# A change to a kernel

A Trainium2 kernel in raw Bass. Each change is traced through the code before it is run; then its result is given, and at the end why.

## The inputs

From the reference program:

~~~python
D_MODEL = 1024
BATCH = 1
SEQ = 512
DEPTH = 2
PLE_DIM = 256
EPS = 1e-6
BLOCK = 128
SB_HEADS = 8
SB_DIM = 64
SB_WIDTH = SB_HEADS * SB_DIM
HG_HEADS = 4
HG_DK = 128
HG_DV = 128
HG_QK = HG_HEADS * HG_DK
HG_V = HG_HEADS * HG_DV
HG_CHUNK = 64
AB_SPLITS = [SB_WIDTH] * 3 + [HG_QK] * 2 + [HG_V] * 2
AB_IN = sum(AB_SPLITS)
AB_OUT = SB_WIDTH + HG_V
SW_HEADS = 16
SW_KV_HEADS = 4
SW_DIM = 64
SW_GROUP = SW_HEADS // SW_KV_HEADS
WINDOW = 128
C_IN = (SW_HEADS + 2 * SW_KV_HEADS) * SW_DIM
C_OUT = SW_HEADS * SW_DIM
N_BUCKETS = 32
MAX_DISTANCE = 128
D_FF = 2816
CONV_W = 3
N_EVEN = (DEPTH + 1) // 2
N_ODD = DEPTH // 2
DEPTH_2 = 1
CHUNK = 64
Q_BLOCK = 128
DIFF_HEADS = 8
DIFF_DH = 64
DIFF_W = DIFF_HEADS * 2 * DIFF_DH
CH_HEADS = 8
CH_DH = 64
CH_W = CH_HEADS * CH_DH
CH_LEFT = 8
REL_CLIP = 128
PEER_HEADS = 8
PEER_NKEYS = 128
PEER_NEXP = PEER_NKEYS * PEER_NKEYS
PEER_DKEY = 128
PEER_TOPK = 16
PEER_BLOCK = 128
IN_COLS = sum(IN_SIZES)
_drawn_inputs = setup_inputs
def setup_inputs(seed=0):
    out = dict(first_inputs(seed))
    for name, value in second_inputs(seed + 1).items():
        if name != "x":
            out[name + "_2"] = value
    return out
def setup_inputs(seed=0):
    import zlib
    import numpy as np
    out = dict(_drawn_inputs(seed))
    spreads = {}
    factors = {'mix_norm': 3.307,
     'hg_out_norm': 5.742,
     'q_norm': 8.0,
     'k_norm': 8.0,
     'sinks': 8.0,
     'ffn_norm': 3.113,
     'ffn_conv_b': 3.078,
     'ple_norm': 8.0,
     'norm1_w_2': 6.333,
     'b_gate_2': 8.0,
     'diff_lq1_2': 8.0,
     'diff_lk1_2': 5.402,
     'diff_lq2_2': 4.599,
     'diff_lk2_2': 3.41,
     'diff_subln_w_2': 8.0,
     'chunk_rel_bias_2': 8.0,
     'norm2_w_2': 8.0,
     'peer_wq_2': 6.434,
     'peer_keys_2': 6.447,
     'peer_u_2': 7.09,
     'peer_v_2': 6.433,
     'final_norm_w_2': 2.782}
    for name, (base, spread) in spreads.items():
        noise = np.random.default_rng([zlib.crc32(name.encode()), seed]).standard_normal(out[name].shape)
        drawn = base * np.exp(spread * noise) if base else spread * noise
        out[name] = __import__('jax').numpy.asarray(drawn.astype(out[name].dtype))
    for name, factor in factors.items():
        out[name] = (out[name] * factor).astype(out[name].dtype)
    return out
~~~

## The kernel

This version passes the check below. Parts that the changes do not touch are left out, as marked.

~~~python
import math
from contextlib import ExitStack, contextmanager
import numpy as np
import concourse.bass as bass
import concourse.mybir as mybir
F32 = mybir.dt.float32
F32R = mybir.dt.float32r
U32 = mybir.dt.uint32
I32 = mybir.dt.int32
ACT = mybir.ActivationFunctionType
ALU = mybir.AluOpType
AX = mybir.AxisListType
P = 128
TOKENS = 512
BLOCKS = TOKENS // P
DENSE_BLOCKS = BLOCKS - 1
DENSE = DENSE_BLOCKS * P
D_MODEL = 1024
D_TILES = D_MODEL // P
# ... lines 20 to 36 left out
PEER_HEADS, PEER_KEYS, TOPK = 8, 128, 16
# ... lines 38 to 47 left out
    at, out = 0, {}
# ... lines 49 to 60 left out
    row, col = np.arange(P)[:, None], np.arange(P)[None, :]
# ... lines 62 to 89 left out
    def __init__(self, memory, tiles, low=None):
        self.memory, self.tiles = memory, tiles
# ... lines 92 to 96 left out
    def high(self, n):
        return cut(self.memory, n * TOKENS, TOKENS)
    def low(self, n):
        return cut(self.low_memory, n * TOKENS, TOKENS)
    def __call__(self, n):
        return self.high(n), self.low(n)
def cut(ap, start, size):
    return ap[:, bass.ds(start, size)]
# ... lines 105 to 114 left out
KB = 1024
X_AT = 14 * KB
B_AT = X_AT + 32 * KB
HN_AT = B_AT + 56 * KB
SMALL_AT = HN_AT + 32 * KB
def split_product(k, out, left, right, start, stop):
    for n, (a, b) in enumerate(((0, 0), (1, 0), (0, 1))):
        last = k.nc.tensor.matmul(out, left[a], right[b], start=start and n == 0, stop=stop and n == 2,
                                  skip_group_check=True)
        if n == 0:
            begun = last
    return begun, last
class Core:
    def __init__(self, nc, ctx, dram):
        self.nc, self.ctx, self.dram = nc, ctx, dram
# ... lines 130 to 132 left out
        self.ring = ctx.enter_context(nc.sbuf_tensor("weights_split", [P, RING * 2 * SLOT], F32R))
        self.arena = nc.sbuf_base
        assert self.arena % 32 == 0
        self.pointer, self.named = SMALL_AT + 512, 0
        self.consts, self.columns = self.take(CONST_N), self.take(COLUMN_N)
        assert self.arena + self.pointer <= nc.sbuf_usable_end
        self.banks = ctx.enter_context(nc.psum_tensor("banks", [P, 8, 512], F32))
        self.raw_in = [self.sem(f"weights_raw_in_{i}") for i in range(RING)]
        self.high_made = self.sem("weights_high_made")
# ... lines 142 to 146 left out
        self.freed = {"vector": self.sem("dense_freed_vector"), "scalar": self.sem("dense_freed_scalar")}
        self.x_high, self.x_low, self.squared, self.summed, self.inverted = (
            self.sem(s) for s in ("operand_high", "operand_low", "squared", "squares_summed", "norm_inverted"))
# ... lines 150 to 152 left out
        self.pointer = 0
    def sbuf(self, name, shape):
        return self.ctx.enter_context(self.nc.sbuf_tensor(name, shape, F32))
    @contextmanager
    def scope(self, at=None):
        before = self.pointer
        if at is not None:
            self.pointer = at
        yield
        self.pointer = before
    def take(self, columns, dtype=F32):
        self.named += 1
        at = self.arena + self.pointer
        self.pointer += (4 * columns + 31) // 32 * 32
        return self.nc.alloc_sbuf_tensor_at(f"memory_{self.named}", [P, columns], dtype, offset=at)[:, :]
# ... lines 168 to 170 left out
        before = self.counts.get(name, 0)
        self.counts[name] = before + count
        return before
    def sem(self, name):
        if self.period is None:
            return self.ctx.enter_context(self.nc.semaphore(name))
        self.period_sems.append(self.period.enter_context(self.nc.semaphore(name)))
        return self.period_sems[-1]
    def lasting(self, name):
        if name not in self.kept:
            self.kept[name] = self.ctx.enter_context(self.nc.semaphore(name))
        return self.kept[name]
# ... lines 183 to 186 left out
        stages, before = [], []
# ... lines 188 to 195 left out
        for period, _ in before:
# ... lines 197 to 208 left out
        at, width = CONST_AT[name]
        return self.consts[:, at:at + width]
    def column(self, name, index=None):
        at, width = COLUMN_AT[name]
# ... lines 213 to 216 left out
        at = place * 2 * SLOT + n * P
# ... lines 218 to 241 left out
        self.memory = k.banks[:, index, :]
        self.before = k.users.get(index)
# ... lines 244 to 252 left out
    def await_filled(self, eng):
        eng.wait_ge(self.k.filled, self.fill)
    def await_read(self, eng):
        eng.wait_ge(*self.free)
class Held:
    def __init__(self, k, index, free):
        self.memory, self.before, self.free = k.banks[:, index, :], k.users.get(index), free
        k.users[index] = self
    def await_free(self, pe):
        if self.before is not None:
            pe.wait_ge(*self.before.free)
class Operand(Split):
    def __init__(self, k, memory, tiles, low=None):
# ... lines 266 to 276 left out
    for kk in range(ktiles):
        if awaited:
            operand.await_tile(pe, kk)
        begun, last = split_product(k, bank.memory, weight(k, pe, first + kk), operand(kk), kk == 0, kk == ktiles - 1)
# ... lines 281 to 284 left out
    def __init__(self, k, gain, memory, common, by_token=False):
        self.k, self.gain, self.memory, self.by_token = k, gain, memory, by_token
        self.squares, self.total, self.deviation = common.work[0:2], common.work[2], common.work[3]
        self.rstd, self.token_deviation, self.token_rstd = common.rstd, common.token_deviation, common.token_rstd
# ... lines 289 to 296 left out
        self.ready = k.reserve("inverted", 2 if self.by_token else 1) + 1
# ... lines 298 to 300 left out
        k.nc.scalar.activation(self.out.high(n), h, ACT.Copy, scale=k.column(self.gain, n)).then_inc(k.x_high, 1)
# ... lines 302 to 331 left out
        k.nc.scalar.activation(self.deviation, self.sum_bank.memory, ACT.Sqrt, bias=k.const("eps"),
                               scale=1.0 / D_MODEL).then_inc(k.freed["scalar"], 1)
# ... lines 334 to 347 left out
        self.work = [k.take(512) for _ in range(4)]
        self.rstd = k.take(512)
        self.embedding = k.take(PLE_TILES * 512)
        with k.scope(at=SMALL_AT):
# ... lines 352 to 360 left out
    with k.scope(at=B_AT):
        squares, spare = [k.take(512) for _ in range(D_TILES)], k.take(8)
# ... lines 363 to 388 left out
def normed_heads(k, normed, tiles, evacuate, parts, width, value_of, meet=False):
# ... lines 390 to 459 left out
    high_made = act_in.made_before
    taps, bias = f"conv{layer}", f"conv_b{layer}"
    first = k.take_tiles(2 * FF_TILES * D_TILES)
    scaled, tapped, convolved, silu_done, multiplied = (
        k.lasting("ffn_" + s) for s in ("scaled", "tapped", "convolved", "silu", "multiplied"))
# ... lines 465 to 505 left out
        def low(s):
            gate, up = banks[s]
            dve.wait_ge(k.x_high, high_made + s + 1)
            v.tensor_tensor(act_in.low(s), up.memory, act_in.high(s).bitcast(F32), ALU.subtract).then_inc(k.x_low, 1)
# ... lines 510 to 533 left out
        def high(s):
            act.wait_ge(multiplied, pairs_before + s + 1)
            a.activation(act_in.high(s), banks[s][1].memory, ACT.Copy).then_inc(k.x_high, 1)
# ... lines 537 to 548 left out
    scaled, gated, mixed = (k.lasting("ple_" + s) for s in ("scaled", "gated", "mixed"))
    before = layer * D_TILES
# ... lines 551 to 614 left out
        with k.scope(at=X_AT + 16 * KB):
# ... lines 616 to 619 left out
        self.bank = Bank(self.k, "vector")
# ... lines 621 to 657 left out
def opening_layer(k, common, hn, after_norm):
    LEVELS, PERIOD, STICK_AT, LAST = 7, 8, 9, 40
# ... lines 660 to 665 left out
    rows = BiasRows(k)
    def units(count, dtype=F32):
        return [k.take(512, dtype) for _ in range(count)]
    with k.scope(at=X_AT):
        values_b, values_a = units(BLOCKS), units(BLOCKS)
        part, softplus, behind_0, behind_1, odd_queries = (k.take(n) for n in (1280, 1280, 256, 128, 512))
    with k.scope(at=B_AT):
        queries_a, keys_a, queries_b, keep, decay, forget = (units(4) for _ in range(6))
        k_turned, to_end, from_start, states = units(4)
    gathered, gated, squares, silu_gate = k_turned, to_end, from_start, decay
    difference, scores = forget[0:2], forget[2:4]
    q_part, k_part = common.work[0:2], common.work[2:4]
    with k.scope(at=B_AT):
        stick_high, head_low, head_high, stick_low = (units(4, F32R) for _ in range(4))
    masks, weights = common.embedding, part
    with k.scope(at=SMALL_AT + 64):
        columns = Columns(k, 40)
    zero, one, inverse, share, lower, rest, chunk_decay, sums, factor = (columns(4) for _ in range(9))
    class Mixed(Operand):
        def high(self, n):
            return (stick_high if n % 2 else head_high)[n // 2]
        def low(self, n):
            return (stick_low if n % 2 else head_low)[n // 2]
# ... lines 689 to 695 left out
    (scored, absolute, exp_neg, log1p, summed, exponents, weighted, applied, half_high, half_low) = (
        k.sem("stick_" + s) for s in ("scored", "absolute", "exp_neg", "log1p", "softplus", "exponents", "weights",
                                      "applied", "half_high", "half_low"))
# ... lines 699 to 702 left out
    made = [Bank(k, "vector") for _ in range(3)]
# ... lines 704 to 753 left out
        at = BAND_AT[j]
# ... lines 755 to 765 left out
        mm = k.nc.tensor.matmul
# ... lines 767 to 919 left out
        work = products()
# ... lines 921 to 943 left out
        for _ in work:
# ... lines 945 to 1265 left out
        self.memory, self.at = k.take(count), 0
# ... lines 1267 to 1269 left out
def window_layer(k, common, normed, after_norm):
    STEPS, LAST, PAIRS, BAND = 32, 35, SW_HEADS // 2, 2 * P + 1
    with k.scope(at=X_AT):
        key_pairs = k.take(SW_KV * 512)
        normed_q = [k.take(512) for _ in range(2)]
        raw_q, squares, deviation = k.take(512), k.take(512), k.take(512)
        turned = [k.take(512) for _ in range(3)]
    with k.scope(at=0):
        probs = [k.take(2 * BAND) for _ in range(3)]
    with k.scope(at=B_AT):
# ... lines 1280 to 1282 left out
    with k.scope(at=B_AT):
# ... lines 1284 to 1286 left out
    with k.scope(at=SMALL_AT + 64):
        columns = Columns(k, 12)
    shift, total, inverse = (columns(4) for _ in range(3))
    (keys_made, keys_copied, q_made, small_made, scored, biased, exped, evened,
     turned_up, copied, attended, squared, rooted, inverted) = (
# ... lines 1292 to 1297 left out
    made, sums, value_banks = [Bank(k, "vector")], [], []
# ... lines 1299 to 1316 left out
    score_banks = [Held(k, 2 + f, (biased, 2 * STEPS - 1 + f)) for f in range(2)]
# ... lines 1318 to 1336 left out
        mm = k.nc.tensor.matmul
# ... lines 1338 to 1448 left out
        work = products()
# ... lines 1450 to 1464 left out
        for _ in work:
# ... lines 1466 to 1510 left out
        order = [("late", 0, 0), ("query", 2, 0), ("query", 2, 1), ("late", 0, 1)]
# ... lines 1512 to 1518 left out
        def low(i):
            dve.wait_ge(k.x_high, mixed.made_before + i + 1)
            v.tensor_tensor(mixed.low(i), out_banks[i % 2].memory, mixed.high(i).bitcast(F32),
                            ALU.subtract).then_inc(k.x_low, 1)
# ... lines 1523 to 1603 left out
        def high(i):
            act.wait_ge(attended, 4 * i + 4)
            a.activation(mixed.high(i), out_banks[i % 2].memory, ACT.Copy).then_inc(k.x_high, 1)
# ... lines 1607 to 1643 left out
def branches(k, common, normed, after_norm):
    DIFF_STEPS, STEPS, LAST = 32, 48, 53
    with k.scope(at=X_AT):
# ... lines 1647 to 1652 left out
        gathered = [k.take(512) for _ in range(2)]
        third_turned = k.take(512)
    with k.scope(at=X_AT):
# ... lines 1656 to 1660 left out
    with k.scope(at=gate_at):
        merged_high = k.take(8 * 512, F32R)
    with k.scope(at=low_at):
        merged = Operand(k, merged_high, 8, k.take(8 * 512, F32R))
    with k.scope(at=SMALL_AT + 64):
        columns = Columns(k, 67)
    even, odd = common.work[0:3], [common.work[3], odd_buffer]
    turned = [cut(common.embedding, n * 512, 512) for n in range(2)] + [third_turned]
    bias = [cut(table, 1024 + n * 512, 512) for n in range(2)]
    shift, total, inverse, ratio, squares_sum, spread, factor, minus = (
        columns(n) for n in (4, 16, 8, 2, 8, 8, 8, 5))
# ... lines 1672 to 1709 left out
    score_banks = [Held(k, 2 + f, (biased, 2 * STEPS - 1 + f)) for f in range(2)]
# ... lines 1711 to 1841 left out
    def vector(dve):
# ... lines 1843 to 1866 left out
        def biased_scores(t, f):
# ... lines 1868 to 1872 left out
            v.tensor_tensor_reduce(out=buffer(t, f), in0=score_banks[f].memory[:, 0:(t % 4 + 1) * P], in1=bias_of(t, f),
                                   scale=1.0, scalar=3e38, op0=ALU.add, op1=ALU.min,
# ... lines 1875 to 1885 left out
        def evacuate_dense(n):
            out, scale = dense_place(n)
# ... lines 1888 to 1901 left out
        def gather(group):
            bank = out_banks[group % 2].memory
            if group < 8:
# ... lines 1905 to 1908 left out
                parts, by = 4, factor[:, at]
            else:
# ... lines 1911 to 1913 left out
                parts, by = 8, inverse
# ... lines 1915 to 1919 left out
        def low(group):
            operand, n = (out_d, group) if group < 8 else (out_c, group - 8)
            dve.wait_ge(k.x_high, operand.made_before + n + 1)
            v.scalar_tensor_tensor(out=operand.low(n), in0=turn_banks[turn_uses[group] % 2].memory,
                                   scalar=k.column("subln", 0) if group < 8 else 1.0, in1=operand.high(n).bitcast(F32),
                                   op0=ALU.mult, op1=ALU.subtract).then_inc(k.x_low, 1)
# ... lines 1926 to 1973 left out
    def scalar(act):
        a = k.nc.scalar
        def make_bias(head):
            if head >= 2:
                act.wait_ge(biased, 8 * (head - 1))
            a.activation(bias[head % 2], k.const("distance"), ACT.Copy,
                         scale=cut(k.const("slopes"), head, 1)).then_inc(bias_made, 1)
# ... lines 1981 to 2006 left out
        def high(group):
            operand, n = (out_d, group) if group < 8 else (out_c, group - 8)
            act.wait_ge(turned_up, turn_uses[group] + 1)
            a.activation(operand.high(n), turn_banks[turn_uses[group] % 2].memory, ACT.Copy,
                         scale=k.column("subln", 0) if group < 8 else 1.0).then_inc(k.x_high, 1)
# ... lines 2012 to 2055 left out
    return [Stage(whole, vector, scalar, meet=False)]
def expert_layer(k, common, normed):
    SLOTS, UNITS = PEER_KEYS // 2, 2 * PEER_KEYS
    BATCH, DEPTH, PORTION, GROUP, GROUPS_KEPT = 4, 4, 32, 4, 3
# ... lines 2060 to 2074 stand in the diff
            if unit <= u1:
                return c0 + (c1 - c0) * (unit - u0) // (u1 - u0)
        return marks[-1][1]
    def share(total, n, count):
        return range(n * total // count, (n + 1) * total // count)
    with k.scope(at=HN_AT):
        hn = Operand(k, k.take(2 * D_TILES * TOKENS, F32R), D_TILES)
# ... lines 2082 to 2085 left out
    with k.scope(at=B_AT):
        queries = k.take(D_TILES * TOKENS)
        turned = k.take(3 * DENSE)
# ... lines 2089 to 2091 left out
        picked, pick, shifted, exped_s = (k.take(PEER_HEADS * TOPK) for _ in range(4))
        row_col, row_col_f, chosen = k.take(2 * P), k.take(2 * P), k.take(3 * P)
        match = k.take(PEER_HEADS * TOPK * TOPK)
        total, inverse = k.take(8), k.take(8)
# ... lines 2096 to 2102 stand in the diff
        assert k.pointer <= HN_AT
    with k.scope(at=X_AT):
        gates, kept = [k.take(GROUP * DENSE) for _ in range(2)], [k.take(GROUP * DENSE) for _ in range(2)]
        assert k.pointer <= B_AT
    with k.scope(at=scratch_at):
        gates.append(k.take(GROUP * DENSE))
        kept.append(k.take(GROUP * DENSE))
        assert k.pointer <= scratch_at + 16 * KB
# ... lines 2111 to 2151 stand in the diff
    results_out = [k.lasting(f"experts_results_out_{n}") for n in range(2)]
    row_in = [k.lasting(f"experts_row_in_{n}") for n in range(len(gathered))]
    query_first = k.take_tiles(8 * D_TILES)
    query_banks = []
    for n in range(D_TILES):
        query_banks.append(Bank(k, "vector"))
        if n == 0:
# ... lines 2159 to 2167 stand in the diff
    tokens = k.banks[:, 6:8, :].rearrange("p b n -> p (b n)")
    out_banks = [Held(k, n, None) for n in range(2 * DENSE_BLOCKS)]
    matrix_after = {n: list(share(batches, n - MATRIX_FIRST, MATRIX_COUNT))
                    for n in range(MATRIX_FIRST, MATRIX_FIRST + MATRIX_COUNT)}
# ... lines 2172 to 2176 left out
    def halves(unit):
        place, half = unit_place(unit)[0], unit % 2 * D_MODEL
        raw = cut(k.raw, place * SLOT + half, D_MODEL)
        high = cut(k.ring, place * 2 * SLOT + half, D_MODEL)
        low = cut(k.ring, (place * 2 + 1) * SLOT + half, D_MODEL)
# ... lines 2182 to 2190 left out
    def tensor(pe):
        mm = k.nc.tensor.matmul
        def score(r, s):
            if r == 0 and s == 0:
                pe.wait_ge(keys_in, 16)
                query_banks[-1].await_read(pe)
                for bank in score_banks:
                    bank.await_free(pe)
            else:
                pe.wait_ge(copied, 4 * r + 2 * s)
            if s == 0 and r >= 3:
                pe.wait_ge(emptied, 3 * (r - 2))
            b = ORDER[r]
# ... lines 2204 to 2210 stand in the diff
            for bank in token_banks:
                bank.await_free(pe)
            for n in range(D_TILES):
                last = mm(tokens[:, n * P:(n + 1) * P], cut(k.h, n * TOKENS + DENSE, P), k.const("ident"), start=True,
                          stop=True, skip_group_check=True)
            last.then_inc(residual_turned, 1)
        def turn_tokens():
# ... lines 2218 to 2224 stand in the diff
            bank = hidden_banks[n]
            bank.await_free(pe)
            unit_begins(pe, n)
# ... lines 2228 to 2236 stand in the diff
        def turn_choices(r):
            pe.wait_ge(copied, 4 * min(r + 2, BLOCKS))
            pe.wait_ge(chosen_ready, r + 1)
            if r >= 2:
                pe.wait_ge(emptied, 3 * (r - 1))
            for n in range(3):
                last = k.nc.tensor.transpose(score_banks[0].memory[:, n * P:(n + 1) * P], chosen[:, n * P:(n + 1) * P],
# ... lines 2244 to 2259 stand in the diff
            accumulate(k, pe, query_banks[n], query_first + n * D_TILES, normed.out, D_TILES, n == 0)
            if n == 0:
                normed.tensor_sums(pe)
        score(0, 0)
# ... lines 2264 to 2276 left out
        for b in range(DENSE_BLOCKS):
            for half in range(2):
                bank = out_banks[2 * b + half]
                bank.await_free(pe)
                for n in range(4):
                    mm(bank.memory[:, n * P:(n + 1) * P],
                       cut(k.h, (4 * half + n) * TOKENS + b * P, P), k.const("ident"), start=n == 0, stop=False,
                       skip_group_check=True)
# ... lines 2285 to 2291 left out
        for e in range(PEER_KEYS - 2):
            unit_begins(pe, PEER_KEYS + e)
            pe.wait_ge(ready, e + 1)
            for b in range(DENSE_BLOCKS):
                for half in range(2):
                    begun, last = apply(e, b, half)
# ... lines 2298 to 2303 left out
        for b in range(DENSE_BLOCKS):
            for half in range(2):
                begun, _ = apply(PEER_KEYS - 2, b, half)
# ... lines 2307 to 2310 left out
    def sparse(dve, i):
        v = k.nc.vector
        j = i % DOTS
        row = gathered[homes[i]]
# ... lines 2315 to 2328 left out
    def vector(dve):
        v = k.nc.vector
        steps_done, sparse_done = [0], [0]
# ... lines 2332 to 2335 left out
        def normalise(n):
            y = common.work[n % 2]
            if n >= 2:
                dve.wait_ge(k.x_low, hn.made_before + n - 1)
            v.scalar_tensor_tensor(out=y, in0=cut(k.h, n * 512, 512), scalar=k.column(normed.gain, n), in1=common.rstd,
# ... lines 2341 to 2347 stand in the diff
            def then(instruction):
# ... lines 2349 to 2355 stand in the diff
                k.hold(dve)
            def ranked(count, width, values, spare, top, where):
                def of(memory, n, size):
                    return memory[:, n * size:(n + 1) * size]
# ... lines 2360 to 2406 left out
            dve.wait_ge(exp_out, r + 1)
# ... lines 2408 to 2411 left out
            share = share_of if sparse_block else chosen[:, 2 * P:3 * P]
            v.tensor_tensor(share.rearrange("p (h r) -> p h r", h=PEER_HEADS), exps,
                            inverse.unsqueeze(2).broadcast_to(by_head), ALU.mult).then_inc(chosen_ready, 1)
# ... lines 2415 to 2429 stand in the diff
            if e >= 2:
                dve.wait_ge(ready, e - 1)
            place = e // GROUP % GROUPS_KEPT
            gate4 = gates[place].rearrange("p (c j t) -> p c j t", c=portions, j=GROUP)
            v.tensor_tensor(gated[e % 2].rearrange("p (c t) -> p c t", c=portions),
                            cut(kept[place], e % GROUP * DENSE, DENSE).rearrange("p (c t) -> p c t", c=portions),
                            gate4[:, :, e % GROUP, :], ALU.mult).then_inc(multiplied, 1)
        def gated_low(e):
            dve.wait_ge(high_made, e + 1)
            v.tensor_tensor(operand_low(e % 4), gated[e % 2], operand_high(e % 4).bitcast(F32),
                            ALU.subtract).then_inc(ready, 1)
        def value_low(unit):
            raw, high, low = halves(unit)
            place, turn = unit_place(unit)
            dve.wait_ge(k.weights_ready[place], turn * PIECES + PIECES // 2)
            dve.wait_ge(unit_high, unit + 1)
            v.tensor_tensor(low, raw, high.bitcast(F32), ALU.subtract).then_inc(k.weights_ready[place], PIECES // 2)
# ... lines 2447 to 2454 stand in the diff
        normalised_low(D_TILES - 1)
        scratch_bank.await_free(dve)
# ... lines 2457 to 2468 stand in the diff
                gated_low(e - 1)
                if by_vector(PEER_KEYS + e - 1):
                    value_low(PEER_KEYS + e - 1)
# ... lines 2472 to 2491 left out
    def scalar(act):
        a = k.nc.scalar
        def unit_split(unit):
            place, turn = unit_place(unit)
            raw, high, _ = halves(unit)
# ... lines 2497 to 2514 left out
        def activate(n):
# ... lines 2516 to 2521 left out
            if n % 2:
                act.wait_ge(activated, n + 1)
                act.dma_start(k.dram["hidden"][n // 2], buffer).then_inc(hidden_written[n // 2 % 2], 16)
        def empty_choices(r):
            b = ORDER[r]
            act.wait_ge(turned_up, r)
            for n in range(3):
                a.activation(cut(turned, n * DENSE + b * P, P), score_banks[0].memory[:, n * P:(n + 1) * P],
                             ACT.Copy).then_inc(emptied, 1)
        def copy_matrix(g):
# ... lines 2532 to 2547 stand in the diff
                          k.dram["routing"].rearrange("c p j t -> p c (j t)")[
                              :, :, group * GROUP * PORTION:(group + 1) * GROUP * PORTION]).then_inc(group_in[place], 16)
            act.dma_start(kept[place].rearrange("p (s n) -> p s n", s=GROUP // 2),
                          k.dram["hidden"].rearrange("s p n -> p s n")[
                              :, group * (GROUP // 2):(group + 1) * (GROUP // 2), :]).then_inc(group_in[place], 16)
        act.dma_start(key_table, k.dram["peer_keys"]).then_inc(keys_in, 16)
# ... lines 2554 to 2560 stand in the diff
        copy_scores(0, 0)
        copy_scores(0, 1)
        keep_residual()
        unit_split(2)
        unit_split(3)
        for n in range(PEER_KEYS):
            for r in range(1, BLOCKS):
                if n in (SCORE_AT[r], SCORE_AT[r] + 1):
                    copy_scores(r, n - SCORE_AT[r])
                if n == TURN_AT[r]:
# ... lines 2571 to 2576 stand in the diff
                    a.activation(exped_s, shifted, ACT.Exp).then_inc(exp_out, 1)
            if n == LOAD_AT:
                for p in range(2):
                    act.wait_ge(stored[p], 16 * (portions // 2))
            if n >= LOAD_AT and n < LOAD_AT + GROUPS_KEPT:
                load(n - LOAD_AT)
            activate(n)
            for g in matrix_after.get(n, ()):
# ... lines 2585 to 2605 stand in the diff
        for n, b in enumerate(ORDER):
            for half in range(2):
                if n == 0:
                    act.wait_ge(eaten, 2 * DOTS)
                else:
                    act.wait_ge(out_filled, 2 * b + half + 1)
                a.activation(squares[half], k.banks[:, 2 * b + half, :], ACT.Square,
                             accum_out=result_sums[:, 2 * n + half:2 * n + half + 1]).then_inc(result_summed, 1)
            act.wait_ge(result_sized, n + 1)
            a.activation(deviation[:, BLOCKS + n:BLOCKS + n + 1], deviation[:, n:n + 1], ACT.Sqrt, bias=k.const("eps"),
                         scale=1.0 / D_MODEL).then_inc(result_rooted, 1)
# ... lines 2617 to 2621 left out
    def send(act, n):
        b = ORDER[n]
        act.wait_ge(result_made, 2 * n + 2)
        act.dma_start(k.dram["out"][b * P:(b + 1) * P, :], results[n % 2]).then_inc(results_out[n % 2], 16)
    def pool_part(pool):
        issued = [0]
        def fetch(i):
# ... lines 2629 to 2638 stand in the diff
            j = i % DOTS
            k.nc.gpsimd.indirect_dma_start(
                gathered[home], None, table,
                bass.IndirectOffsetOnAxis(ap=expert[:, j:j + 1].bitcast(U32), axis=0)).then_inc(row_in[home], 16)
        def make_low(unit, n):
            raw, high, low = halves(unit)
            k.nc.gpsimd.tensor_tensor(cut(low, n * PIECE, PIECE), cut(raw, n * PIECE, PIECE),
                                      cut(high, n * PIECE, PIECE).bitcast(F32),
                                      ALU.subtract).then_inc(k.weights_ready[unit_place(unit)[0]], 1)
        for unit in range(UNITS):
            if not by_vector(unit):
                pool.wait_ge(unit_high, unit + 1)
# ... lines 2651 to 2659 stand in the diff
        while issued[0] < 2 * DOTS:
            fetch(issued[0])
            issued[0] += 1
    k.expert_pool = pool_part
# ... lines 2664 to 2684 left out
def program(nc, dram):
    ctx = ExitStack()
    with ctx:
# ... lines 2688 to 2692 left out
        with k.scope(at=HN_AT):
            hn = k.take(2 * D_TILES * TOKENS, F32R)
# ... lines 2695 to 2737 left out
        def _(pool):
            def split(place, turn):
                raw = k.raw[:, place * SLOT:(place + 1) * SLOT]
                high = k.ring[:, place * 2 * SLOT:place * 2 * SLOT + SLOT]
                low = k.ring[:, place * 2 * SLOT + SLOT:(place + 1) * 2 * SLOT]
# ... lines 2743 to 2774 left out
def weight_stream(a):
# ... lines 2776 to 2782 left out
    def by_token(w):
        return w.reshape(D_TILES, P, -1, P).transpose(0, 2, 1, 3).reshape(-1, P, P)
    def alternating(gate, mix):
        both = [feature(w, t).reshape(D_TILES, t, P, P) for w, t in ((gate, D_TILES), (mix, PLE_TILES))]
        return np.concatenate(both, axis=1).reshape(-1, P, P)
    ab, c, w2 = a["ab_w_in"][0], a["c_w_in"][0], a["w_in_2"][0]
    parts = [ab[:, n * 512:(n + 1) * 512] for n in range(7)]
# ... lines 2790 to 2819 left out
def column_array(a):
    def down(v):
        return v.reshape(-1, P).T
    def rows(v):
# ... lines 2824 to 2850 left out
def build(nc, shapes):
    dram = {n: nc.dram_tensor(f"in_{n}", s, F32, kind="ExternalInput").ap() for n, s in shapes.items()}
    dram["out"] = nc.dram_tensor("out_0", (TOKENS, D_MODEL), F32, kind="ExternalOutput").ap()
    dram["window_rows"] = nc.dram_tensor("window_rows", (SW_HEADS, P, BUCKET_ROWS), F32).ap()
    dram["chunk_rows"] = nc.dram_tensor("chunk_rows", (CH_HEADS, P, TOKENS + P - 1), F32).ap()
    dram["hidden"] = nc.dram_tensor("hidden", (PEER_KEYS // 2, P, 2 * DENSE), F32).ap()
    dram["routing"] = nc.dram_tensor("routing", (DENSE // 32, P, PEER_KEYS, 32), F32).ap()
# ... lines 2858 to 2867 left out
~~~

## The check

Each version is built for the chip and then run in the instruction-level simulator with its race detector on. The run must end, and the outputs must be finite and agree with the reference within bounds. A version can fail by a data race, a semaphore race, a deadlock, NaN or inf, wrong values, a read of memory that it has not written, or a refusal by the build. The simulator fills memory that was never written with NaN and refuses most reads of bytes that still belong to an earlier tile. The race detector takes semaphore waits and drains, with what follows from them, as order. Queue order serves between TensorE's matmuls and transposes, except in the row-tile case below; on another engine it does not order a compute instruction's write after an earlier compute instruction's read, whatever the distance. It also counts as data races, when nothing orders them, two engines on one PSUM bank and 32-partition quadrant, reads included; two matmuls from different row tiles of one tiling mode into one bank and quadrant; and two Pool instructions in which different Q7 cores both read or both write the same 16 partitions, the cores being counted from each operand's start partition. A wait on an engine's compute instruction covers its earlier compute instructions. Most reads of SBUF or PSUM bytes last written under another tensor's name are refused, padding included.

## Change 1, to the kernel above

~~~diff
--- before.py
+++ after.py
@@ -2060,15 +2060,15 @@
     batches, per_portion, portions = DENSE // BATCH, PORTION // BATCH, DENSE // PORTION
     lists = 2 * PEER_HEADS
     ORDER = [DENSE_BLOCKS] + list(range(DENSE_BLOCKS))
-    SCORE_AT, EXP_AT, TURN_AT = [0, 8, 27, 47], [15, 37, 59, 81], [None, 43, 65, 84]
-    MATRIX_FIRST, MATRIX_COUNT, LOAD_AT = 85, 36, 124
-    IN_ROUTE, IN_MATRIX, BEFORE_GATES = [0, 20, 22, 22], 20, 14
-    BEFORE_VALUES = sum(IN_ROUTE) + IN_MATRIX + BEFORE_GATES
-    DOTS, DOTTED_AT, VALUES_AT, SPARSE_END = P, 24, 26, 123
-    EARLY = 30
+    DOTS = P
+    SCORE_AT, EXP_AT, TURN_AT = [0, 8, 27, 50], [15, 38, 60, 82], [None, 45, 67, 88]
+    MATRIX_FIRST, MATRIX_COUNT, LOAD_AT = 89, 34, 125
+    IN_ROUTE, IN_MATRIX, BEFORE_GATES = [0, 22, 22, 22], 50, 12
+    assert sum(IN_ROUTE) + IN_MATRIX + BEFORE_GATES == DOTS
+    SPARSE_END = 123
     def planned(unit):
-        marks = [(19, 0), (39, 20), (61, 42), (83, 64), (121, 84), (PEER_KEYS, BEFORE_VALUES),
-                 (PEER_KEYS + DOTTED_AT, DOTS), (PEER_KEYS + VALUES_AT, DOTS), (PEER_KEYS + SPARSE_END, 2 * DOTS)]
+        marks = [(19, 0), (42, 22), (64, 44), (86, 66), (122, 116), (PEER_KEYS, DOTS), (PEER_KEYS + 1, DOTS),
+                 (PEER_KEYS + SPARSE_END, 2 * DOTS)]
         if unit <= marks[0][0]:
             return 0
         for (u0, c0), (u1, c1) in zip(marks, marks[1:]):
@@ -2096,7 +2096,7 @@
     with k.scope(at=X_AT):
         staging = [k.take(PEER_KEYS * PORTION) for _ in range(2)]
     with k.scope(at=scratch_at):
-        rows, cols = [k.take(BATCH * P) for _ in range(DEPTH)], [k.take(BATCH * P) for _ in range(DEPTH)]
+        hots = [k.take(2 * BATCH * P) for _ in range(DEPTH)]
         expert_f, expert, share_of, hid, applied = (k.take(P) for _ in range(5))
         result_sums, deviation, rstd, spare = k.take(2 * BLOCKS), k.take(2 * BLOCKS), k.take(BLOCKS), k.take(8)
         gathered = [k.take(D_MODEL) for _ in range(2)]
@@ -2111,41 +2111,59 @@
     with k.scope(at=B_AT):
         operand = k.take(2 * 4 * DENSE, F32R)
     with k.scope(at=B_AT):
-        gathered += [k.take(D_MODEL) for _ in range(4)]
+        of_block = [k.take(D_MODEL) for _ in range(BLOCKS)]
     with k.scope(at=HN_AT):
-        gain_row, results, squares = k.take(D_MODEL), [k.take(D_MODEL) for _ in range(2)], [k.take(512) for _ in range(2)]
-        gathered += [k.take(D_MODEL) for _ in range(4)]
-        assert k.pointer <= SMALL_AT
-    FIRST, QUERY, LAST = (0, 1), (2, 3, 4, 5), (5, 6, 7, 8, 9)
+        parts = [k.take(D_MODEL) for _ in range(2 * BLOCKS)]
+    with k.scope(at=HN_AT):
+        gain_row, results = k.take(D_MODEL), [k.take(D_MODEL) for _ in range(2)]
+    with k.scope(at=HN_AT + 16 * KB):
+        squares = [k.take(512) for _ in range(2)]
+    gathered += [of_block[DENSE_BLOCKS], parts[DENSE_BLOCKS], parts[BLOCKS + DENSE_BLOCKS]]
+    ALWAYS = list(range(len(gathered)))
+    gathered += of_block[0:DENSE_BLOCKS]
+    ASKED = ALWAYS + list(range(len(ALWAYS), len(gathered)))
+    gathered += [parts[5], parts[6]]
+    LATE = ALWAYS + [len(gathered) - 2, len(gathered) - 1]
+    AFTER_HIDDEN = len(gathered) - 2
+    gathered += [parts[0], parts[1], parts[2], parts[4]]
+    APPLIED = LATE + list(range(len(gathered) - 4, len(gathered)))
+    TAIL_FREE = 2 * DOTS - 24
     residual = k.nc.alloc_sbuf_tensor_at("experts_residual", [P, D_MODEL], F32, offset=k.arena)[:, :]
     gated = [cut(x, 0, DENSE) for x in common.work[2:4]]
     three, quad = [P, BATCH, P], [P, PEER_HEADS, TOPK, TOPK]
     best4 = best.rearrange("p (s h r) -> p h s r", h=PEER_HEADS, s=2)
+    def by_block(x):
+        return x.rearrange("p (b t) -> p b t", t=P)
+    def hn_tile(side, n):
+        half = cut(hn.memory, side * D_TILES * TOKENS, D_TILES * TOKENS)
+        return half.rearrange("p (b k t) -> p k b t", b=BLOCKS, k=D_TILES)[:, n]
+    def by_scalar(g):
+        return g % 3 != 2
     def operand_high(n):
         return cut(operand, n * DENSE, DENSE)
     def operand_low(n):
         return cut(operand, (4 + n) * DENSE, DENSE)
     homes = []
     for i in range(2 * DOTS):
-        if i < EARLY:
-            homes.append(FIRST[i % 2])
-        elif i < BEFORE_VALUES:
-            homes.append((FIRST + QUERY)[i % 6])
+        if i < DOTS:
+            homes.append(ASKED[i % (6 if i < 12 else 7 if i < 33 else 8)])
+        elif i < TAIL_FREE:
+            homes.append(APPLIED[(i - DOTS) % len(APPLIED)])
         else:
-            homes.append((FIRST + LAST)[(i - BEFORE_VALUES) % 7])
+            homes.append(LATE[(i - TAIL_FREE) % len(LATE)])
     uses, before = [], []
     for i, home in enumerate(homes):
         uses.append(homes[:i + 1].count(home))
         before.append(max([j for j in range(i) if homes[j] == home], default=None))
-    (keys_in, normalised, scored, copied, order, exp_in, exp_out, chosen_ready, turned_up, emptied, activated, rows_ready,
-     cols_ready, made, matrix_copied, iota_placed, multiplied, high_made, ready, used, out_filled, gain_in, result_summed,
+    (keys_in, normalised, scored, copied, order, exp_in, exp_out, chosen_ready, turned_up, emptied, activated, hot,
+     weighted, made, matrix_copied, iota_placed, multiplied, high_made, ready, used, out_filled, gain_in, result_summed,
      result_sized, result_rooted, result_inverted, result_made, unit_begun, unit_high, residual_turned, residual_kept,
-     tokens_turned, indexed, eaten, weighed, applied_made) = (k.lasting("experts_" + s) for s in (
+     tokens_turned, indexed, eaten, weighed, applied_made, scaled) = (k.lasting("experts_" + s) for s in (
          "keys_in", "normalised", "scored", "scores_copied", "order", "to_exp", "exped", "chosen", "turned", "emptied",
-         "activated", "rows", "columns", "made", "matrix_copied", "iota_placed", "multiplied", "high_made", "ready",
+         "activated", "hot", "weighted", "made", "matrix_copied", "iota_placed", "multiplied", "high_made", "ready",
          "used", "out_filled", "gain_in", "result_summed", "result_sized", "result_rooted", "result_inverted",
          "result_made", "unit_begun", "unit_high", "residual_turned", "residual_kept", "tokens_turned", "indexed",
-         "sparse_eaten", "weighed", "applied_made"))
+         "sparse_eaten", "weighed", "applied_made", "scaled"))
     hidden_written = [k.lasting(f"experts_hidden_written_{n}") for n in range(2)]
     stored = [k.lasting(f"experts_stored_{n}") for n in range(2)]
     group_in = [k.lasting(f"experts_group_in_{n}") for n in range(GROUPS_KEPT)]
@@ -2159,9 +2177,10 @@
             normed.reserve_sums()
     k.hidden_first = first_slot = k.take_slots(2 * SLOTS)
     score_banks = [Held(k, n, (matrix_copied, batches - 1 + n)) for n in range(2)]
-    scratch_bank = Held(k, 2, (cols_ready, batches))
+    scratch_bank = Held(k, 2, (weighted, batches // 3))
     index_f, best_cols = cut(scratch_bank.memory, 0, lists * TOPK), cut(scratch_bank.memory, 256, PEER_HEADS * TOPK)
     ranks_row, iota = cut(scratch_bank.memory, 384, TOPK), cut(scratch_bank.memory, 384, P)
+    shares = cut(scratch_bank.memory, 0, DENSE)
     index4 = index_f.rearrange("p (s h r) -> p h s r", h=PEER_HEADS, s=2)
     hidden_banks = [Bank(k, None, (activated, n + 1), index=3 + n % 3) for n in range(PEER_KEYS)]
     token_banks = [Held(k, 6 + n, (eaten, DOTS)) for n in range(2)]
@@ -2204,7 +2223,7 @@
             half = slice(64 * s, 64 * s + 64)
             for h in range(PEER_HEADS):
                 last = mm(score_banks[h // 4].memory[:, h % 4 * P:(h % 4 + 1) * P],
-                          queries[half, h * TOKENS + b * P:h * TOKENS + (b + 1) * P],
+                          of_block[b][half, h * P:(h + 1) * P],
                           key_table[half, h * P:(h + 1) * P], start=True, stop=True, skip_group_check=True)
             last.then_inc(scored, 1)
         def turn_residual():
@@ -2218,7 +2237,7 @@
             pe.wait_ge(residual_kept, 2)
             for n in range(D_TILES):
                 for side in range(2):
-                    last = mm(tokens[:, n * P:(n + 1) * P], hn(n)[side][:, DENSE:TOKENS].bitcast(F32),
+                    last = mm(tokens[:, n * P:(n + 1) * P], hn_tile(side, n)[:, DENSE_BLOCKS].bitcast(F32),
                               k.const("ident"), start=side == 0, stop=side == 1, skip_group_check=True)
             last.then_inc(tokens_turned, 1)
         def hidden(n):
@@ -2228,9 +2247,9 @@
             for kk in range(D_TILES):
                 if n == 0:
                     hn.await_tile(pe, kk)
-                begun, last = split_product(k, cut(bank.memory, 0, DENSE),
+                begun, last = split_product(k, by_block(cut(bank.memory, 0, DENSE)),
                                             k.tile(unit_place(n)[0], n % 2 * D_TILES + kk),
-                                            [x[:, 0:DENSE] for x in hn(kk)], kk == 0, kk == D_TILES - 1)
+                                            [hn_tile(side, kk)[:, 0:DENSE_BLOCKS] for side in range(2)], kk == 0, kk == D_TILES - 1)
                 if kk == 0:
                     release_unit(begun, n)
             last.then_inc(k.filled, 1)
@@ -2244,16 +2263,18 @@
                                              k.const("ident"))
             last.then_inc(turned_up, 1)
         def matrix(g):
-            pe.wait_ge(rows_ready, g + 1)
-            pe.wait_ge(cols_ready, g + 1)
+            if by_scalar(g):
+                pe.wait_ge(scaled, BATCH * sum(by_scalar(n) for n in range(g + 1)))
+            else:
+                pe.wait_ge(weighted, sum(not by_scalar(n) for n in range(g + 1)))
             if g >= 2:
                 pe.wait_ge(matrix_copied, g - 1)
             else:
                 pe.wait_ge(emptied, 3 * DENSE_BLOCKS)
+            by_key = score_banks[g % 2].memory.rearrange("p (n t) -> p t n", t=BATCH)
             for t in range(BATCH):
-                s = slice(t * P, (t + 1) * P)
-                last = mm(score_banks[g % 2].memory[:, s], rows[g % DEPTH][:, s], cols[g % DEPTH][:, s], start=True,
-                          stop=True, skip_group_check=True)
+                last = mm(by_key[:, t, :], cut(hots[g % DEPTH], t * P, P), cut(hots[g % DEPTH], (BATCH + t) * P, P),
+                          start=True, stop=True, skip_group_check=True)
             last.then_inc(made, 1)
         for n in range(D_TILES):
             query_banks[n].await_free(pe)
@@ -2341,7 +2362,7 @@
                                    op0=ALU.mult, op1=ALU.mult).then_inc(normalised, 1)
         def normalised_low(n):
             dve.wait_ge(k.x_high, hn.made_before + n + 1)
-            v.tensor_tensor(hn.low(n), common.work[n % 2], hn.high(n).bitcast(F32), ALU.subtract).then_inc(k.x_low, 1)
+            v.tensor_tensor(hn_tile(1, n), by_block(common.work[n % 2]), hn_tile(0, n).bitcast(F32), ALU.subtract).then_inc(k.x_low, 1)
         def route(r):
             step, left = [0], [IN_ROUTE[r]]
             sparse_block = ORDER[r] == DENSE_BLOCKS
@@ -2349,7 +2370,7 @@
                 steps_done[0] += 1
                 step[0] += 1
                 instruction.then_inc(order, 1)
-                if left[0] > 2 and (r > 1 or step[0] > 2):
+                if left[0] > 2 and (r > 1 or step[0] > 1):
                     consume(1)
                     left[0] -= 1
                 dve.wait_ge(order, steps_done[0])
@@ -2415,15 +2436,17 @@
         def one_hot(g):
             if g >= DEPTH:
                 dve.wait_ge(made, g - DEPTH + 1)
-            for t in range(BATCH):
-                at = g * BATCH + t
-                last = v.tensor_scalar(rows[g % DEPTH][:, t * P:(t + 1) * P], iota, cut(turned, at, 1),
-                                       cut(turned, 2 * DENSE + at, 1), ALU.is_equal, ALU.mult)
-            last.then_inc(rows_ready, 1)
-            v.tensor_tensor(cols[g % DEPTH].rearrange("p (t n) -> p t n", t=BATCH),
-                            iota.unsqueeze(1).broadcast_to(three),
-                            cut(turned, DENSE + g * BATCH, BATCH).unsqueeze(2).broadcast_to(three),
-                            ALU.is_equal).then_inc(cols_ready, 1)
+            both = [P, 2, BATCH, P]
+            v.tensor_tensor(hots[g % DEPTH].rearrange("p (s t n) -> p s t n", s=2, t=BATCH),
+                            iota.unsqueeze(1).unsqueeze(1).broadcast_to(both),
+                            turned[:, 0:2 * DENSE].rearrange("p (s t) -> p s t", s=2)[
+                                :, :, g * BATCH:(g + 1) * BATCH].unsqueeze(3).broadcast_to(both),
+                            ALU.is_equal).then_inc(hot, 1)
+        def weigh_rows(g):
+            rows = cut(hots[g % DEPTH], 0, BATCH * P).rearrange("p (t n) -> p t n", t=BATCH)
+            dve.wait_ge(hot, g + 1)
+            v.tensor_tensor(rows, rows, cut(shares, g * BATCH, BATCH).unsqueeze(2).broadcast_to(three),
+                            ALU.mult).then_inc(weighted, 1)
         def gate(e):
             if e % GROUP == 0:
                 dve.wait_ge(group_in[e // GROUP % GROUPS_KEPT], 32 * (e // GROUP // GROUPS_KEPT + 1))
@@ -2447,8 +2470,8 @@
         normed.vector_invert(dve)
         for n in range(D_TILES):
             query_banks[n].await_filled(dve)
-            v.tensor_tensor(cut(queries, n * 512, 512), query_banks[n].memory, common.rstd,
-                            ALU.mult).then_inc(k.freed["vector"], 1)
+            v.tensor_tensor(queries.rearrange("p (b h t) -> p h b t", b=BLOCKS, h=PEER_HEADS)[:, n],
+                            by_block(query_banks[n].memory), by_block(common.rstd), ALU.mult).then_inc(k.freed["vector"], 1)
             normalise(n)
             if n:
                 normalised_low(n - 1)
@@ -2457,12 +2480,13 @@
         for r in range(BLOCKS):
             route(r)
         dve.wait_ge(emptied, 3 * DENSE_BLOCKS)
-        dve.wait_ge(iota_placed, 1)
+        dve.wait_ge(iota_placed, 2)
         for g in range(batches):
             one_hot(g)
             consume(len(share(IN_MATRIX, g, batches)))
+            if not by_scalar(g):
+                weigh_rows(g)
         consume(BEFORE_GATES)
-        assert sparse_done[0] == BEFORE_VALUES
         for e in range(PEER_KEYS):
             gate(e)
             if e:
@@ -2532,16 +2556,21 @@
             portion = g // per_portion
             if g % per_portion == 0 and portion >= 2:
                 act.wait_ge(stored[portion % 2], 16 * (portion // 2))
-            by_token = staging[portion % 2].rearrange("p (j t) -> p t j", t=PORTION)
+            by_key = staging[portion % 2].rearrange("p (j t) -> p j t", t=PORTION)
             act.wait_ge(made, g + 1)
             at = g % per_portion * BATCH
-            a.activation(by_token[:, at:at + BATCH, :],
-                         score_banks[g % 2].memory.rearrange("p (t n) -> p t n", t=BATCH),
+            a.activation(by_key[:, :, at:at + BATCH],
+                         score_banks[g % 2].memory.rearrange("p (n t) -> p n t", t=BATCH),
                          ACT.Copy).then_inc(matrix_copied, 1)
             if g % per_portion == per_portion - 1:
                 act.wait_ge(matrix_copied, g + 1)
                 act.dma_start(k.dram["routing"][portion].rearrange("p j t -> p (j t)"),
                               staging[portion % 2]).then_inc(stored[portion % 2], 16)
+        def scale_rows(g):
+            act.wait_ge(hot, g + 1)
+            for t in range(BATCH):
+                row = cut(hots[g % DEPTH], t * P, P)
+                a.activation(row, row, ACT.Copy, scale=cut(turned, 2 * DENSE + g * BATCH + t, 1)).then_inc(scaled, 1)
         def load(group):
             place = group % GROUPS_KEPT
             act.dma_start(gates[place].rearrange("p (c n) -> p c n", c=portions),
@@ -2554,7 +2583,7 @@
         normed.scalar_root(act)
         for n in range(D_TILES):
             act.wait_ge(normalised, n + 1)
-            a.activation(hn.high(n), common.work[n % 2], ACT.Copy).then_inc(k.x_high, 1)
+            a.activation(hn_tile(0, n), by_block(common.work[n % 2]), ACT.Copy).then_inc(k.x_high, 1)
             if n == 5:
                 unit_split(0)
                 unit_split(1)
@@ -2571,6 +2600,8 @@
                     empty_choices(r)
                     if r == BLOCKS - 1:
                         a.activation(iota, k.const("iota"), ACT.Copy).then_inc(iota_placed, 1)
+                        act.wait_ge(emptied, 3 * DENSE_BLOCKS)
+                        a.activation(shares, cut(turned, 2 * DENSE, DENSE), ACT.Copy).then_inc(iota_placed, 1)
             for r in range(BLOCKS):
                 if n == EXP_AT[r]:
                     act.wait_ge(exp_in, r + 1)
@@ -2585,21 +2616,24 @@
                 copy_matrix(g)
             if n + 2 * RING < PEER_KEYS + 3:
                 unit_split(n + 2 * RING)
+            for g in matrix_after.get(n + 1, ()):
+                if by_scalar(g):
+                    scale_rows(g)
         for p in range(2):
             act.wait_ge(hidden_written[p], 16 * (SLOTS // 2))
-        act.dma_start(gain_row, k.dram["final_row"]).then_inc(gain_in, 16)
         for e in range(PEER_KEYS):
             if e == 0:
-                act.wait_ge(eaten, BEFORE_VALUES)
+                act.wait_ge(eaten, DOTS)
+                a.activation(applied, hid, ACT.Gelu).then_inc(weighed, 1)
+            if e == SPARSE_END:
+                act.wait_ge(eaten, max(i for i in range(2 * DOTS) if homes[i] > LATE[-1]) + 1)
+                act.dma_start(gain_row, k.dram["final_row"]).then_inc(gain_in, 16)
             act.wait_ge(multiplied, e + 1)
             if e >= 4:
                 act.wait_ge(used, e - 3)
             a.activation(operand_high(e % 4), gated[e % 2], ACT.Copy).then_inc(high_made, 1)
             if e >= 3:
                 unit_split(PEER_KEYS + e)
-            if e == DOTTED_AT:
-                act.wait_ge(eaten, DOTS)
-                a.activation(applied, hid, ACT.Gelu).then_inc(weighed, 1)
             if e % GROUP == GROUP - 1 and e // GROUP + GROUPS_KEPT < PEER_KEYS // GROUP:
                 load(e // GROUP + GROUPS_KEPT)
         a.activation(spare[:, 0:1], k.const("eps"), ACT.Sqrt)
@@ -2629,10 +2663,13 @@
             home = homes[i]
             if i == 0:
                 pool.wait_ge(indexed, 1)
-            if i == EARLY:
-                pool.wait_ge(scored, 2 * BLOCKS)
-            if home >= 6 and uses[i] == 1:
-                hidden_banks[-1].await_filled(pool)
+            if uses[i] == 1:
+                if home == 2 or home in ASKED[len(ALWAYS):]:
+                    pool.wait_ge(scored, 2 if home == 2 else 2 * (home - len(ALWAYS)) + 4)
+                if home in (3, 4):
+                    pool.wait_ge(tokens_turned, 1)
+                if home >= AFTER_HIDDEN:
+                    hidden_banks[-1].await_filled(pool)
             if before[i] is not None:
                 pool.wait_ge(eaten, before[i] + 1)
             table = k.dram["peer_u"] if i < DOTS else k.dram["peer_v"]
@@ -2651,9 +2688,13 @@
                 k.hold(pool)
                 for n in range(PIECES // 2):
                     make_low(unit, n)
-            ahead = 1 if unit < 50 else 4
-            seen = unit - 3 if unit < PEER_KEYS else unit
-            goal = min(2 * DOTS, planned(seen) + ahead) if unit > 21 else 0
+            if unit < PEER_KEYS:
+                ahead = 4 if unit < 32 else 5 if unit < 54 else 6
+                goal = planned(unit - 3) + ahead if unit > 20 else 0
+            else:
+                goal = min(2 * DOTS, planned(unit) + 8)
+            if unit < PEER_KEYS + 3:
+                goal = min(goal, DOTS + len(ALWAYS))
             while issued[0] < goal:
                 fetch(issued[0])
                 issued[0] += 1
~~~

### Trace

1. Hunks in order.
- Constants: `SCORE_AT`, `EXP_AT`, `TURN_AT`, the matrix and load steps, the `IN_*` counts and the `planned` marks.
- `rows`/`cols` become four `hots`.
- `of_block` (four tensors at B_AT) and `parts` (eight at HN_AT) are added. `gain_row`, `results` and `squares` are placed anew, and the `gathered` homes are rebuilt.
- `by_block`, `hn_tile` and `by_scalar` are added. Semaphores `hot`, `weighted` and `scaled` replace `rows_ready` and `cols_ready`.
- The release of scratch bank 2 changes and `shares` is put in it.
- PE: the score operand, the token turn, the hidden operands and the matrix waits and output change.
- DVE: `normalised_low`, `one_hot`, `weigh_rows` and the layout of `queries` change.
- ACT: the copy of `hn` high, `copy_matrix`, `scale_rows`, `shares`, Gelu at e = 0 and the later gain load.
- Pool: home waits and goals.

2. Constants. 0+22+22+22 = 66, and 66+50+12 = 128 = `DOTS`, so the assert holds. `batches` = 384/4 = 96. The matrix steps n = 89..122 take 2 or 3 batches each: n=89 takes 0,1 and n=122 ends with 95.

3. Space of `hots`: 4 tensors of 2\*4\*128\*4 = 4096 bytes are 16384 bytes. The old rows and cols were 8 of 2048 bytes, the same sum.

4. Homes. `gathered` begins with 2, then come of_block[3] = 2, parts[3] = 3 and parts[7] = 4. Homes 5,6,7 are of_block[0..2], 8,9 are parts[5],[6], and 10..13 are parts[0],[1],[2],[4]. Could Pool overwrite queries too soon? Block b = home-5 is scored at r = b+1, finishing at 2b+4, and the code waits `2 * (home - len(ALWAYS)) + 4`. Block 3 is scored first, value 2, and home 2 waits 2. Matches.

5. Homes 3 and 4 wait `tokens_turned`, and on PE `hn_tile(side, n)[:, DENSE_BLOCKS]` is read only by that turn; hidden takes `[:, 0:DENSE_BLOCKS]`. With layout (b k t), each block is 1024 columns, so high block 3 is part 3 and low block 3 is part 7. Homes from 8 up wait for the last hidden bank. `operand` covers 12 KB from B_AT, which is of_block[0..2]; ACT waits `eaten >= DOTS` before writing it, and home 2 lies above. These overwrites are ordered.

6. Names. The same aliases call for a second look: which accesses to these aliases are reads of existing data? The query product is written through `queries.rearrange("p (b h t) -> p h b t", ...)[:, n]`, where `queries = k.take(D_TILES * TOKENS)` at B_AT. The size is 4096 columns, 16384 bytes, bytes 0..16383 from B_AT. Each call to `take` does `self.named += 1` and allocates `memory_{self.named}`, so this is one tensor with its own name.

7. `of_block = [k.take(D_MODEL) for _ in range(BLOCKS)]` is in another `scope(at=B_AT)`. It makes four further tensors with four other names, at offsets 0, 4096, 8192 and 12288. The score now reads `of_block[b][half, h * P:(h + 1) * P]`. For score(0,0), b = ORDER[0] = 3, half = 0:64, h = 0: bytes 12288..12799. Their last writer is the DVE `tensor_tensor` for n = 0, b = 3, at queries column 3\*1024 + 0, byte 12288. The address and the value are right, but the writer's name is `queries`'s and the reader's is of_block[3]'s.

8. Does any line write of_block under its own name before the score? The indirect DMA into home 2 first waits `scored >= 2`, and homes 5..7 wait 4, 6 and 8. Those come after the reads. No printed line binds `of_block` to a cut of `queries`. The check says that most reads of bytes last written under another tensor's name are refused. The first score matmul meets that on every schedule.

9. By contrast `hn_tile` cuts `hn.memory`, the tensor that ACT and DVE write through the same helper, so the read keeps its name. `parts` are written by Pool's gathers before their DVE reads. `by_block` is only a view.

10. Matrix handshake. one_hot(g) waits `made >= g-3`, which frees hots[g%4]. ACT scales after `hot >= g+1`, four increments each, and PE waits 4 times the number of scalar batches up to g. For g=0 that is 4, for g=1 it is 8; for g=2, weighted 1. g=95 has 95%3 = 2, so weighted 32 = `batches // 3` is the last read of bank 2. Each wait also covers the one-hot transitively.

11. Bank 2. `shares` overwrites columns 0..383 of index_f and best_cols. ACT has waited turned_up 3, behind `chosen_ready` 4 on PE, so the last routing's DVE work up to the share is over. DVE waits `iota_placed, 2` before reading. The scalar copy waits `emptied` 9 first. No bank clash shows.

12. Could ACT and DVE block one another? At n ACT asks for batches of n+1, at most 3 beyond those copied; with last copied L, one_hot(L+3) asks made >= L, already reached. At n=88, `iota_placed` is raised before the scale loop. The Pool side depends partly on left-out lines, but its `planned(unit-3)+6` runs ahead of the 50 rows consumed.

13. Operand rules. The `both` shape [P,2,4,128] has three free dims, like `quad`. The `by_key` output of matmul steps 4 fp32 inside one bank: slow, but 512 columns in all. `scale` is a [P,1] fp32 SBUF pointer, which the Trainium skill's ScalarE activation page allows. Nothing here stops the build.

14. Weighing: data values, waits and space hold up where printed. The score reads data in the right bytes through a tensor that never wrote them, certain on every schedule and early, before any later output. The forecast is a refused read at the first score matmul.

Verdict before the run: it reads memory that it has not written, or goes out of bounds (chance of passing: 9 in 100).

### Result

The version read memory that it had not written, or went out of bounds.

~~~text
RuntimeError: Attempt to read data for sbuf tensor memory_190_238 (id: 198) accessed memory that's potentially conflicting with
  - memory_147_195 (line 167, 
~~~

## Trying a fix

Steps 6 to 8 found this. The 43 takes separating memory_190 from memory_147 likely place of_block[3] and `queries` there; the message is cut after line 167. The score must read block b through `queries`, its writer. Names ending in 238 and 195 are likely counters.

~~~diff
--- before.py
+++ after.py
@@ -2224,5 +2224,5 @@
             for h in range(PEER_HEADS):
                 last = mm(score_banks[h // 4].memory[:, h % 4 * P:(h % 4 + 1) * P],
-                          of_block[b][half, h * P:(h + 1) * P],
+                          queries[half, (b * PEER_HEADS + h) * P:(b * PEER_HEADS + h + 1) * P],
                           key_table[half, h * P:(h + 1) * P], start=True, stop=True, skip_group_check=True)
             last.then_inc(scored, 1)
~~~

The column (8b + h) * 128 of `queries` is byte for byte the place the old operand named, and the vector engine wrote it under that name. Pool's gathers still write and the dot products still read `of_block` under its own name, after the `scored` waits. No space or count changes. The remaining risk is a second fault hidden behind the first score: a race over the new homes, the in-place weighing, or a deadlock between the new plans. Chance of passing: 66 in 100.

The patched version passed the check.

The pass confirms that the operand's tensor name was the fault. The patch only quiets the check: the same bytes are read in the same order, and a chip, on which the patched version was not run, would by the code get the same data. Nothing of the change is given up. Binding `of_block` to cuts of `queries` would be another place, untested. The try's placing of both tensors by 43 takes leans on left-out lines 2089 to 2091.

## Why change 1 failed

The rule comes from the check: most reads of bytes last written under another tensor's name are refused, even where address, value and order are right. Before the change the score read `queries` directly, under the name that DVE had written. By the code a chip would read the right data, since `query_banks[-1].await_read(pe)` waits for the last query product. Only the checker objects.

The trace in hindsight. The forecast was right, by the right cause. Steps 6 to 8 decided it, and they hold; step 8's waits of 2, 4, 6 and 8 recount correctly. The result confirms the refusal. The patched version, which differs only in this operand, passed, so in the simulator the homes, handshakes, bank 2 and operand shapes of steps 4, 5, 10, 11, 12 and 13 brought no failure. Step 12 rested partly on left-out lines for the Pool side. The trace named no second fault, and none showed.

To carry over. When a relayout adds new `take` tensors over bytes an older tensor occupies, check for each read that the last writer used the same tensor name, even where address, value and semaphore order are all right.
